# A change to a kernel

A Trainium2 kernel in raw Bass. Each change is traced through the code before it is run; then its result is given, and at the end why.

## The inputs

From the reference program:

~~~python
D_MODEL = 2048
BATCH = 1
SEQ = 256
DEPTH = 1
DEC_BATCH = 8
DEC_SEQ = 4
PAST_LEN = 2048
PAGE_SIZE = 128
CONV_WIDTH = D_MODEL // 2
CONV_K = 3
POOL_WIDTH = D_MODEL // 2
POOL_WINDOWS = (2, 4, 8, 16)
N_POOL_GROUPS = 4
POOL_GROUP = POOL_WIDTH // N_POOL_GROUPS
POOL_STATE = 15
CHUNK = 128
GMLP_WIDTH = D_MODEL // 2
GMLP_HEAD = 128
GMLP_HEADS = GMLP_WIDTH // GMLP_HEAD
N_BRANCH = 3
IN_COLS = 3 * CONV_WIDTH + POOL_WIDTH + 2 * GMLP_WIDTH + N_BRANCH * D_MODEL
N_GROUPS_MOE = 4
EXP_PER_GROUP = 4
N_EXPERTS = N_GROUPS_MOE * EXP_PER_GROUP
TOP_K = 2
D_FF_EXPERT = D_MODEL // 4
EPS = 1e-6
kernel_name = 'hybrid_conv_pool_gmlp_hmoe_step'
_drawn_inputs = setup_inputs
def setup_inputs(seed: int = 0) -> dict:
    key = jax.random.key(seed)
    ks = jax.random.split(key, 32)
    f32 = jnp.float32
    def nrm(k, shape, scale=1.0):
        return jax.random.normal(k, shape, f32) * scale
    D = D_MODEL
    return {
        'x_prompt': nrm(ks[0], (BATCH, SEQ, D)),
        'x_sample': nrm(ks[1], (DEC_BATCH, DEC_SEQ, D)),
        'c_prompt': nrm(ks[2], (BATCH, D)),
        'c_sample': nrm(ks[3], (DEC_BATCH, D)),
        'state_conv': nrm(ks[4], (DEPTH, DEC_BATCH, CONV_K - 1, CONV_WIDTH)),
        'state_pool': nrm(ks[5], (DEPTH, DEC_BATCH, POOL_STATE, POOL_WIDTH)),
        'w_ada': nrm(ks[6], (DEPTH, D, 6 * D), 0.2 * D ** -0.5),
        'b_ada': nrm(ks[7], (DEPTH, 6 * D), 0.01),
        'g_norm1': 1.0 + nrm(ks[8], (DEPTH, D), 0.05),
        'w_in': nrm(ks[9], (DEPTH, D, IN_COLS), D ** -0.5),
        'conv_w': nrm(ks[10], (DEPTH, CONV_K, CONV_WIDTH), CONV_K ** -0.5),
        'pool_w': nrm(ks[11], (DEPTH, N_POOL_GROUPS, POOL_GROUP, POOL_GROUP), POOL_GROUP ** -0.5),
        'pool_scale': 1.0 + nrm(ks[12], (DEPTH, POOL_WIDTH), 0.1),
        'g_v': 1.0 + nrm(ks[13], (DEPTH, GMLP_WIDTH), 0.05),
        'w_s': nrm(ks[14], (DEPTH, GMLP_HEADS, CHUNK, CHUNK), CHUNK ** -0.5),
        'b_s': 1.0 + nrm(ks[15], (DEPTH, GMLP_HEADS, CHUNK), 0.1),
        'w_br': nrm(ks[16], (DEPTH, N_BRANCH, CONV_WIDTH, D), CONV_WIDTH ** -0.5),
        'w_o': nrm(ks[17], (DEPTH, D, D), D ** -0.5),
        'g_norm2': 1.0 + nrm(ks[18], (DEPTH, D), 0.05),
        'w_rg': nrm(ks[19], (DEPTH, D, N_GROUPS_MOE), D ** -0.5),
        'b_rg': nrm(ks[20], (DEPTH, N_GROUPS_MOE), 0.01),
        'w_re': nrm(ks[21], (DEPTH, D, N_EXPERTS), D ** -0.5),
        'b_re': nrm(ks[22], (DEPTH, N_EXPERTS), 0.01),
        'w_gate': nrm(ks[23], (DEPTH, N_EXPERTS, D, D_FF_EXPERT), D ** -0.5),
        'w_up': nrm(ks[24], (DEPTH, N_EXPERTS, D, D_FF_EXPERT), D ** -0.5),
        'w_down': nrm(ks[25], (DEPTH, N_EXPERTS, D_FF_EXPERT, D), D_FF_EXPERT ** -0.5),
        'g_final': 1.0 + nrm(ks[26], (D,), 0.05),
    }
def setup_inputs(seed=0):
    import zlib
    import numpy as np
    out = dict(_drawn_inputs(seed))
    spreads = {}
    factors = {'b_ada': 2.971,
     'pool_scale': 4.403,
     'b_s': 4.389,
     'g_norm2': 4.323,
     'b_rg': 8.0,
     'b_re': 8.0}
    for name, (base, spread) in spreads.items():
        noise = np.random.default_rng([zlib.crc32(name.encode()), seed]).standard_normal(out[name].shape)
        drawn = base * np.exp(spread * noise) if base else spread * noise
        out[name] = __import__('jax').numpy.asarray(drawn.astype(out[name].dtype))
    for name, factor in factors.items():
        out[name] = (out[name] * factor).astype(out[name].dtype)
    return out
~~~

## The kernel

This version passes the check below. Parts that the changes do not touch are left out, as marked.

~~~python
from contextlib import ExitStack
import concourse.bass as bass
from concourse import mybir
from concourse.bass import ds
F32 = mybir.dt.float32
F32R = mybir.dt.float32r
I32 = mybir.dt.int32
ALU = mybir.AluOpType
ACT = mybir.ActivationFunctionType
AX_X = mybir.AxisListType.X
P = 128
D = 2048
KT = D // P
TP = 256
NB, NL = 8, 4
TS = NB * NL
T = TP + TS
TT = [(0, P), (P, P), (TP, TS)]
NSEQ = 1 + NB
W = D // 2
WT = W // P
NPAR = 4
PST = 15
# ... lines 24 to 35 stand in the diff
MIX_RING = 6
MIX_IT = MIX_TILES // MIX_RING
# ... lines 38 to 42 left out
C_BADA, C_G1, C_G2, C_GF, C_GV, C_PS, C_CW = 0, 96, 112, 128, 144, 152, 160
N_PAR = 184
SH1, SC1, GT1, SH2, SC2, GT2 = (KT * i for i in range(6))
class Tally:
    def __init__(self, eng, sem):
        self.eng, self.sem, self.n, self.at = eng, sem, 0, None
    def loop(self, reg, per):
        self.at, self.reg, self.per, self.k = self.n, reg, per, 0
    def end(self, count):
        assert self.k == self.per, (self.k, self.per)
# ... lines 53 to 58 stand in the diff
        else:
            self.k += 1
            self.eng.wait_ge(self.sem, self.reg * self.per + (self.at + self.k))
def build(nc, x_in, c_in, conv_in, pool_in, par_in, inv_in, w_ada, w_mix, w_gt, w_br, w_o, pool_w, w_s, b_s,
          w_r, b_r, w_gate, w_up, w_down, y_out, conv_out, pool_out, v_out):
    ctx = ExitStack()
    with ctx:
        base = (nc.sbuf_base + 31) // 32 * 32
        def at(name, off, shape, dt=F32):
            return nc.alloc_sbuf_tensor_at(name, shape, dt, offset=base + off)
        def size(shape):
            n = 4
            for s in shape[1:]:
                n *= s
            return n
        def region(off, end, *parts):
            out = []
            for name, shape, dt in parts:
                out.append(at(name, off, shape, dt))
# ... lines 78 to 83 stand in the diff
        o_y = o_h + 2 * KT * T * 4
        o_p = o_y + 3 * KT * T * 4
        o_end = 229344 - base
# ... lines 87 to 89 left out
        adaw = [at(f"adaw{k}", (36 + 8 * k) * KB, [P, 4, 512]) for k in range(2)]
        dring = [at(f"dring{k}", 8 * KB * k, [P, D]) for k in range(12)]
# ... lines 92 to 100 stand in the diff
        pps, pst = [pps0, pps1], [pst0, pst1]
        vsq, = region(o_x, o_x + 12 * KB, ("vsq", [P, WT, T], F32))
# ... lines 103 to 106 left out
        mh, ml = region(o_h, o_y, ("mh", [P, KT, T], F32R), ("ml", [P, KT, T], F32R))
# ... lines 108 to 138 stand in the diff
        x_loaded, c_loaded, par_loaded, mixpar_loaded, x1_loaded = (
            sem(n) for n in ("x_loaded", "c_loaded", "par_loaded", "mixpar_loaded", "x1_loaded"))
        slot_loaded = [sem(f"slot_loaded{k}") for k in range(12)]
# ... lines 142 to 146 left out
        pst_stored = [sem("pst_stored0"), sem("pst_stored1")]
        v_stored, conv_stored = sem("v_stored"), sem("conv_stored")
        w_used = sem("w_used")
# ... lines 150 to 176 stand in the diff
            s, h = k // 2, k % 2
# ... lines 178 to 201 left out
        def _(sp):
# ... lines 203 to 303 left out
            with sp.If(rounds > 1):
                with sp.Fori(1, rounds) as r:
                    with sp.Fori(0, NE) as n:
                        for c in range(12):
                            sp.wait_ge(moe_used, r * (12 * NE) + n * 12 + (c + 1 - 12))
# ... lines 309 to 314 stand in the diff
            sp.wait_ge(v_stored, 16)
# ... lines 316 to 318 left out
        def _(gp):
            chain = Tally(gp, pch)
            def select(m, pattern, base_, mult, op, fill):
                return gp.affine_select(out=m, in_=m, compare_op=op, fill=fill, base=base_, pattern=pattern,
# ... lines 323 to 337 stand in the diff
            select(wst[:], [[0, WT], [1, P]], 0, -1, ALU.is_ge, 0.0)
            select(bd[:], [[0, WT], [1, TS]], 0, -1, ALU.is_ge, 0.0).then_inc(masked, 1)
            def smp(ap):
                return ap[:, TP:T].rearrange("p (b l) -> p b l", l=NL)
# ... lines 342 to 409 left out
            for f in range(WT):
                gp.wait_ge(yc_ready, f + 1)
                gp.tensor_copy(ysp[:, 4 * WT + f, :], proj[:, 5 * WT + f, :]).then_inc(ycs_ready, 1)
# ... lines 413 to 418 stand in the diff
            act.sem_inc(sig_ready, 3)
            for s in from_one["scalar"]:
                act.sem_inc(s, 1)
# ... lines 422 to 433 left out
            def modulate(x, a, shift, q, n):
                act.wait_ge(h_ready, n)
                for f in (4 * q, 4 * q + 2):
                    last = act.activation(x[:, f, 0:TP], x[:, f, 0:TP], ACT.Identity, scale=a[:, f, 0:1],
                                          bias=mod[:, shift + f, 0:1])
                last.then_inc(hp_ready, 1)
# ... lines 440 to 466 left out
            for s in range(MIX_RING):
                mix_step(MIX_IT - 1, s, mix_then_gates)
                if s == 0:
                    for f in range(WT):
                        act.wait_ge(pool_mm, f + 1)
                        act.activation(proj[:, 4 * f + 2, :], bank[6 + f % 2][:, 0:T], ACT.Copy,
                                       scale=par[:, C_PS + f:C_PS + f + 1]).then_inc(yb_ready, 1)
# ... lines 474 to 479 stand in the diff
                if s >= 3:
# ... lines 481 to 494 left out
            for q in range(4):
                act.wait_ge(merged_ready, KT + 1)
                act.activation(mh[:, 4 * q:4 * q + 4, :], merged[:, 4 * q:4 * q + 4, :], ACT.Copy).then_inc(mh_ready, 1)
            with act.Fori(0, 4) as v:
                for k in range(3, 9):
# ... lines 500 to 518 stand in the diff
                    act.activation(xg[:, 4 * q:4 * q + 2, :],
# ... lines 520 to 534 left out
            act.wait_ge(rounds_ready, 1)
            rounds = act.value_load(rnd[0:1, 0:1], min_val=1, max_val=-(-T // CAP))
# ... lines 537 to 545 stand in the diff
            chain = Tally(dve, dch)
            dve.sem_inc(x1_ready, 3)
            for s in from_one["vector"]:
                dve.sem_inc(s, 1)
            def tt(out, a, b, op):
                return dve.tensor_tensor(out, a, b, op)
# ... lines 552 to 563 left out
            def smp(ap):
                return ap.rearrange("p (b l) -> p b l", l=NL)
            def seqs(ap):
                return ap[:, 1:NSEQ].unsqueeze(2).broadcast_to([P, NB, NL])
# ... lines 568 to 572 left out
            def scales(a, first, g):
                chain.link(dve.scalar_tensor_tensor(a[:], mod[:, first:first + KT, :], 1.0,
                                                    par[:, g:g + KT].unsqueeze(2).broadcast_to([P, KT, NSEQ]),
                                                    ALU.add, ALU.mult))
            def modulate(x, a, shift, q):
                sl = slice(4 * q, 4 * q + 4)
                def seqs4(ap):
                    return ap[:, :, 1:NSEQ].unsqueeze(3).broadcast_to([P, 4, NB, NL])
                xs = x[:, sl, TP:T].rearrange("p f (b l) -> p f b l", l=NL)
                chain.link(tt(xs, xs, seqs4(a[:, sl, :]), ALU.mult))
                for f in (4 * q + 1, 4 * q + 3):
                    dve.tensor_scalar(x[:, f, 0:TP], x[:, f, 0:TP], a[:, f, 0:1], mod[:, shift + f, 0:1], ALU.mult, ALU.add)
                tt(xs, xs, seqs4(mod[:, shift + 4 * q:shift + 4 * q + 4, :]), ALU.add).then_inc(h_ready, 1)
# ... lines 586 to 674 left out
            for s in range(3):
                for k in (2 * s + 3, 2 * s + 4)[:1 if s == 2 else 2]:
# ... lines 677 to 717 stand in the diff
                dve_ = dst.rearrange("p t (g j) -> p t g j", g=NG)
                return tt(dve_, col(OHG, 4).unsqueeze(3).broadcast_to([P, 3, NG, EPG]),
                          four.unsqueeze(2).broadcast_to([P, 3, NG, EPG]), ALU.mult)
# ... lines 721 to 730 stand in the diff
            chain.link(tt(col(36), col(36), col(37), ALU.mult))
# ... lines 732 to 734 left out
            chain.link(tt(col(26, 4), col(OH2, 4), wide(col(37), 4), ALU.mult))
# ... lines 736 to 762 stand in the diff
                   iota[:].unsqueeze(1).unsqueeze(1).broadcast_to([P, 3, EPG, CAP]),
# ... lines 764 to 773 stand in the diff
                                    bank[5 if q % 2 == 0 else 7].rearrange("p (a n) -> p a n", a=2)).then_inc(xg_d, 1)
                for e in range(EPG):
# ... lines 776 to 779 left out
                    tt(hid[:], sg[:], bank[1].rearrange("p (f c) -> p f c", f=FT)[:, :, CAP:2 * CAP], ALU.mult)\
                        .then_inc(hid_ready, 1)
                    dve.wait_ge(moe_used, m1 * 12)
                    dve.tensor_copy(ye[:, 512:1024], bank[3][:]).then_inc(ye_d, 1)
            rounds = dve.value_load(rnd[0:1, 0:1], min_val=1, max_val=-(-T // CAP))
# ... lines 785 to 809 stand in the diff
            for s in from_one["tensor"]:
                pe.sem_inc(s, 1)
            mm = pe.matmul
            def sums(src, n, b, q_of):
                for f in range(n):
                    if f % q_of == 0:
                        sums.quarter += 1
                        pe.wait_ge(sq_ready, sums.quarter)
                    last = mm(bank[b][:, 0:T], ones[:], src[:, f, :], start=f == 0, stop=f == n - 1)
                last.then_inc(sums_done, 1)
            sums.quarter = 0
            def ada_chunk(buf, j, loaded, value):
# ... lines 822 to 825 left out
                last.then_inc(ada_used, 1)
            def ada_select(n):
# ... lines 828 to 834 stand in the diff
            pe.wait_ge(c_loaded, 16)
# ... lines 836 to 929 left out
            with pe.Fori(0, 5) as v:
                for s in range(3):
                    pe.wait_ge(x1_ready, v * 3 + (s + 1))
# ... lines 933 to 963 stand in the diff
                for h in range(2):
                    rows = slice(64 * h, 64 * h + 64)
                    last = mm(bank[b + h][:, 0:T], ye[rows, P * j:P * j + P], sT[e_before % 2][rows, :], start=True,
                              stop=True, tile_position=(64 * h, 0))
                last.then_inc(scat_done, 1)
            def experts(i):
                pe.wait_ge(oh_ready, i + 1)
                pe.wait_ge(acc_ready, i * (8 * EPG) + 1)
                for dp in range(8):
                    b = [4, 5, 6, 7][dp % 4]
# ... lines 974 to 983 stand in the diff
                for e in range(EPG):
# ... lines 985 to 989 left out
                    for c in range(4):
# ... lines 991 to 1001 left out
                        if c == 0:
                            pe.wait_ge(ye_a, m + 1)
                            pe.wait_ge(ye_d, m + 1)
                        for j in (2 * c, 2 * c + 1):
# ... lines 1006 to 1013 stand in the diff
                    last.then_inc(tr_done, 1)
                    pe.wait_ge(hid_ready, m + 1 + 1)
                    for c in range(FT):
                        k = (c + 11) % 12
                        pe.wait_ge(slot_loaded[k], m * 16 + (16 + slot_uses(k)))
                        for b in range(2):
                            for h in range(2):
                                last = mm(bank[2 + b][CAP * h:CAP * h + CAP, :], hid[:, c, :],
# ... lines 1022 to 1032 stand in the diff
            pe.wait_ge(ye_a, rounds * NE + 1)
# ... lines 1034 to 1040 stand in the diff
    import numpy as np
    import concourse.bacc as bacc
    from concourse.bass_utils import run_bass_kernel_spmd
    (x_prompt, x_sample, c_prompt, c_sample, state_conv, state_pool, w_ada, b_ada, g_norm1, w_in, conv_w, pool_w,
     pool_scale, g_v, w_s, b_s, w_br, w_o, g_norm2, w_rg, b_rg, w_re, b_re, w_gate, w_up, w_down, g_final) = (
        np.asarray(a) for a in (
            x_prompt, x_sample, c_prompt, c_sample, state_conv, state_pool, w_ada, b_ada, g_norm1, w_in, conv_w, pool_w,
            pool_scale, g_v, w_s, b_s, w_br, w_o, g_norm2, w_rg, b_rg, w_re, b_re, w_gate, w_up, w_down, g_final))
    def tiles(a):
        return a.reshape(-1, P, *a.shape[1:]).swapaxes(0, 1)
# ... lines 1051 to 1057 left out
    inv = np.array([[1.0 / min(t + 1, 2 << g) for t in range(16)] for g in range(NPAR)], np.float32)
    inv = np.broadcast_to(inv, (P, NPAR, 16))
# ... lines 1060 to 1064 left out
    w_ot = w_o[0].reshape(KT, P, KT, P).transpose(2, 1, 0, 3)
    pw = pool_w[0].reshape(NPAR, 2, P, 2, P).transpose(2, 0, 1, 3, 4)
# ... lines 1067 to 1073 stand in the diff
    outs = {"y": (P, KT, T), "conv_state": (P, WT, 1 + NB, 2), "pool_state": (WT, P, (1 + NB) * PST), "v": (P, WT, TS)}
    nc = bacc.Bacc("TRN2", target_bir_lowering=False, num_devices=1)
# ... lines 1076 to 1085 left out
~~~

## The check

Each version is built for the chip and then run in the instruction-level simulator with its race detector on. The run must end, and the outputs must be finite and agree with the reference within bounds. A version can fail by a data race, a semaphore race, a deadlock, NaN or inf, wrong values, a read of memory that it has not written, or a refusal by the build. The simulator fills memory that was never written with NaN and refuses most reads of bytes that still belong to an earlier tile.

## Change 1, to the kernel above

~~~diff
--- before.py
+++ after.py
@@ -24,12 +24,15 @@
 HALF = 8
 NSPL = 3
 NE, EPG, NG = 16, 4, 4
+NR = NG + NE
 FF = D // 4
 FT = FF // P
 CAP = 64
+TLO_A = 1280
 EPS = 1e-6
 BIG = 3.0e38
 KB = 1024
+SQ_BEFORE = 5
 ADA1_BLOCKS = 8
 ADA_CHUNKS = 4
 MIX_TILES = 48
@@ -53,6 +56,8 @@
         self.n, self.at = self.at + self.per * count, None
     def link(self, ins):
         ins.then_inc(self.sem, 1)
+        self.after()
+    def after(self):
         if self.at is None:
             self.n += 1
             self.eng.wait_ge(self.sem, self.n)
@@ -78,6 +83,7 @@
                 off += (size(shape) + 31) // 32 * 32
             assert off <= end, (parts[0][0], off, end)
             return out
+        UNITS = [(t_, q) for q in range(4) for t_ in range(3)]
         o_m = 52 * KB
         o_s = o_m + KT * T * 4
         o_h = o_s + 2 * NSPL * HALF * P * 4 + 2 * KB
@@ -92,9 +98,9 @@
         wst, = region(48 * KB, 52 * KB, ("wst", [P, WT, P], F32))
         merged, = region(o_m, o_s, ("merged", [P, KT, T], F32))
         o_x = o_m
-        zzs, ctmp, pp, pa, pb_, pps0, pps1, pst0, pst1 = region(
+        zzs, cst, ctmp, pp, pa, pb_, pps0, pps1, pst0, pst1 = region(
             o_x, o_x + 3 * 4 * KB,
-            ("zzs", [P, WT, NB, 6], F32), ("ctmp", [P, T], F32), ("pp", [P, 16 + TP], F32),
+            ("zzs", [P, WT, NB, 6], F32), ("cst", [P, WT, 1 + NB, 2], F32), ("ctmp", [P, T], F32), ("pp", [P, 16 + TP], F32),
             ("pa", [P, 16 + TP + NB * 20], F32), ("pb_", [P, 16 + TP + NB * 20], F32),
             ("pps0", [P, NB, 20], F32), ("pps1", [P, NB, 20], F32),
             ("pst0", [P, (1 + NB) * PST], F32), ("pst1", [P, (1 + NB) * PST], F32))
@@ -108,31 +114,40 @@
         proj, = region(o_y, o_p, ("proj", [P, MIX_TILES, T], F32))
         ysp, = region(o_y, o_p, ("ysp", [P, MIX_TILES, T], F32R))
         xa, sq1 = region(o_y, o_p, ("xa", [P, KT, T], F32), ("sq1", [P, KT, T], F32))
-        x1, acc, h2 = region(o_y, o_p, ("x1", [P, KT, T], F32), ("acc", [P, KT, T], F32), ("h2", [P, KT, T], F32))
-        sq2, = region(o_y + KT * T * 4, o_p, ("sq2", [P, KT, T], F32))
-        xg, = region(o_y + 2 * KT * T * 4, o_p, ("xg", [P, KT, EPG * CAP], F32))
-        htok, ye, gus, sT0, sT1, hid, sg = region(
-            o_h, o_y, ("htok", [P, 3, D], F32), ("ye", [P, D // 2], F32), ("gus", [P, FF], F32),
-            ("sT0", [P, T], F32), ("sT1", [P, T], F32), ("hid", [P, FT, CAP], F32), ("sg", [P, FT, CAP], F32))
+        x1, = region(o_y, o_p, ("x1", [P, KT, T], F32))
+        h2, = region(o_y + 2 * KT * T * 4, o_p, ("h2", [P, KT, T], F32))
+        thi, ye, sT0, sT1, tlo_a = region(
+            o_h, o_y, ("thi", [P, 3, D], F32R), ("ye", [P, D // 2], F32), ("sT0", [P, T], F32), ("sT1", [P, T], F32),
+            ("tlo_a", [P, TLO_A], F32R))
+        sq4, = region(o_h, o_y, ("sq4", [P, KT, T], F32))
+        tlo, gus = region(o_y + KT * T * 4, o_y + 2 * KT * T * 4, ("tlo", [P, 2, D], F32R), ("gus", [P, FF], F32))
+        xg, hid, sg = region(o_y + 2 * KT * T * 4, o_p, ("xg", [P, KT, EPG * CAP], F32), ("hid", [P, FT, CAP], F32),
+                             ("sg", [P, FT, CAP], F32))
         sT = [sT0, sT1]
-        (mod, par, ident, ones, tri, iota, sel9, wr, br, valid, lg, mk, cb, rk, sc, rnd) = region(
-            o_p, o_end, ("mod", [P, 6 * KT, NSEQ], F32), ("par", [P, N_PAR], F32), ("ident", [P, P], F32),
-            ("ones", [P, P], F32), ("tri", [P, P], F32), ("iota", [P, CAP], F32), ("sel9", [P, NSEQ], F32),
-            ("wr", [P, KT, 20], F32), ("br", [P, 20], F32), ("valid", [P, 3], F32), ("lg", [P, 3, 20], F32),
+        lasting = (
+            ("wr", [P, KT, 32], F32), ("mod", [P, 6 * KT, NSEQ], F32), ("par", [P, N_PAR], F32), ("ident", [P, P], F32),
+            ("ones", [P, P], F32), ("tri", [P, P], F32), ("iota", [P, CAP], F32), ("sel", [P, NR], F32),
+            ("w4", [P, 4], F32), ("br", [P, NR], F32), ("valid", [P, 3], F32), ("lg", [P, 3, NR], F32),
             ("mk", [P, 3, NE], F32), ("cb", [P, 3, NE], F32), ("rk", [P, 3, NE], F32),
             ("sc", [P, 3, 40], F32), ("rnd", [P, 8], I32))
-        o_q = o_p + sum((size(s) + 31) // 32 * 32 for s in (
-            [P, 6 * KT, NSEQ], [P, N_PAR], [P, P], [P, P], [P, P], [P, CAP], [P, NSEQ], [P, KT, 20], [P, 20], [P, 3],
-            [P, 3, 20], [P, 3, NE], [P, 3, NE], [P, 3, NE], [P, 3, 40], [P, 8]))
+        wr, mod, par, ident, ones, tri, iota, sel, w4, br, valid, lg, mk, cb, rk, sc, rnd = region(o_p, o_end, *lasting)
+        scaled, = region(o_p, o_p + size([P, KT, 32]), ("scaled", [P, 2, 2, TS], F32))
+        o_q = o_p + sum((size(shape) + 31) // 32 * 32 for _, shape, _ in lasting)
         cT, part = region(o_q, o_end, ("cT", [P, KT, 32], F32), ("part", [P, 512], F32))
         o_q2 = o_q + 4 * KB
         a1, a2, v_var, v_rs, v_t = region(
             o_q2, o_end, ("a1", [P, KT, NSEQ], F32), ("a2", [P, KT, NSEQ], F32), ("v_var", [P, T], F32),
             ("v_rs", [P, T], F32), ("v_t", [P, T], F32))
         sig, gt = region(o_q2, o_end, ("sig", [P, 3, T], F32), ("gt", [P, 2, T], F32))
-        pw, inv, cst = region(o_q2, o_end, ("pw", [P, NPAR, 2, 2, P], F32), ("inv", [P, NPAR, 16], F32),
-                              ("cst", [P, WT, 1 + NB, 2], F32))
-        oh, gc = region(o_q, o_end, ("oh", [P, 3, EPG * CAP], F32), ("gc", [P, 3, EPG, 2, CAP], F32))
+        pw, inv = region(o_q2, o_end, ("pw", [P, NPAR, 2, 2, P], F32), ("inv", [P, NPAR, 16], F32))
+        sqs, sqt, lgp = region(o_q, o_q2, ("sqs", [P, T], F32), ("sqt", [P, T], F32), ("lgp", [P, T], F32))
+        oh, gc, tlo_b = region(o_q, o_end, ("oh", [P, 3, EPG * CAP], F32R), ("gc", [P, 3, EPG, CAP], F32),
+                               ("tlo_b", [P, D - TLO_A], F32R))
+        def rest_rows(t_, f0, n):
+            if t_ < 2:
+                return tlo[:, t_, f0:f0 + n]
+            return tlo_a[0:TS, f0:f0 + n] if f0 < TLO_A else tlo_b[0:TS, f0 - TLO_A:f0 - TLO_A + n]
+        print('FREE', o_end - o_q)
         bank = [ctx.enter_context(nc.psum_tensor(f"bank{k}", [P, 512], F32)) for k in range(8)]
         def sem(name):
             return ctx.enter_context(nc.semaphore(name))
@@ -150,27 +165,27 @@
         ada_used = sem("ada_used")
         ada_sel = sem("ada_sel")
         sums_done, pool_mm, vtr_done, mix_mm = (sem(n) for n in ("sums_done", "pool_mm", "vtr_done", "mix_mm"))
-        logits_done, htr_done, rank_done = sem("logits_done"), sem("htr_done"), sem("rank_done")
+        logit_sums, logits_done, htr_done, rank_done = (sem(n) for n in ("logit_sums", "logits_done", "htr_done", "rank_done"))
         gath_done, tr_done, st_done, scat_done, moe_used = (
             sem(n) for n in ("gath_done", "tr_done", "st_done", "scat_done", "moe_used"))
         sq_ready, std_ready, part_ready, hh_ready, hi_ready = (
             sem(n) for n in ("sq_ready", "std_ready", "part_ready", "hh_ready", "hi_ready"))
         hp_ready = sem("hp_ready")
         tile_saved = sem("tile_saved")
-        yb_ready, vtok_a, sig_ready, mh_ready, htok_a, exp_ready = (
-            sem(n) for n in ("yb_ready", "vtok_a", "sig_ready", "mh_ready", "htok_a", "exp_ready"))
+        yb_ready, vtok_a, sig_ready, mh_ready, thi_ready, exp_ready, lgp_ready = (
+            sem(n) for n in ("yb_ready", "vtok_a", "sig_ready", "mh_ready", "thi_ready", "exp_ready", "lgp_ready"))
         xg_a, gu_saved, sg_ready, st_ready, ye_a = (
             sem(n) for n in ("xg_a", "gu_saved", "sg_ready", "st_ready", "ye_a"))
-        dch, var_ready, mod_ready, h_ready, hl_ready, lo_ready = (
-            sem(n) for n in ("dch", "var_ready", "mod_ready", "h_ready", "hl_ready", "lo_ready"))
-        vn_ready, vtok_d, yc_ready, merged_ready, ml_ready, x1_ready, h2_ready, htok_d = (
-            sem(n) for n in ("vn_ready", "vtok_d", "yc_ready", "merged_ready", "ml_ready", "x1_ready", "h2_ready",
-                             "htok_d"))
-        exp_in, mk_ready, rounds_ready, oh_ready, gc_ready, xg_d, hid_ready, ye_d, acc_ready, zero_ready, y_ready = (
+        dch, var_ready, mod_ready, h_ready, hl_ready, lo_ready, rs_ready = (
+            sem(n) for n in ("dch", "var_ready", "mod_ready", "h_ready", "hl_ready", "lo_ready", "rs_ready"))
+        vn_ready, vtok_d, yc_ready, merged_ready, ml_ready, x1_ready, tlo_ready = (
+            sem(n) for n in ("vn_ready", "vtok_d", "yc_ready", "merged_ready", "ml_ready", "x1_ready", "tlo_ready"))
+        exp_in, mk_ready, rounds_ready, oh_ready, gc_ready, xg_d, hid_ready, ye_d, acc_ready, round_ready, y_ready = (
             sem(n) for n in ("exp_in", "mk_ready", "rounds_ready", "oh_ready", "gc_ready", "xg_d", "hid_ready",
-                             "ye_d", "acc_ready", "zero_ready", "y_ready"))
-        pch, consts, masked, ya_ready, d_ready, ybs_ready, ycs_ready = (
-            sem(n) for n in ("pch", "consts", "masked", "ya_ready", "d_ready", "ybs_ready", "ycs_ready"))
+                             "ye_d", "acc_ready", "round_ready", "y_ready"))
+        pch, consts, masked, ya_ready, d_ready, ybs_ready, ycs_ready, sqs_ready, hs_ready, tlp_ready, yp_ready = (
+            sem(n) for n in ("pch", "consts", "masked", "ya_ready", "d_ready", "ybs_ready", "ycs_ready", "sqs_ready",
+                             "hs_ready", "tlp_ready", "yp_ready"))
         def mix_unit(it, k):
             if k >= 2 * MIX_RING:
                 it, k = it + 1, k - 2 * MIX_RING
@@ -309,6 +324,7 @@
                             expert_load(n, c)
             for q in range(4):
                 sp.wait_ge(y_ready, q + 1)
+                sp.wait_ge(yp_ready, q + 1)
                 sp.dma_start(y_out[:, 4 * q:4 * q + 4, :], h2[:, 4 * q:4 * q + 4, :]).then_inc(stores, 16)
             sp.wait_ge(stores, 16 * 4)
             sp.wait_ge(conv_stored, 16)
@@ -323,15 +339,16 @@
                                         channel_multiplier=mult)
             gp.memset(bd[:], 0.0)
             gp.memset(ident[:], 0.0)
-            gp.memset(sel9[:], 0.0)
+            gp.memset(sel[:], 0.0)
             gp.memset(tri[:], 1.0)
             gp.memset(valid[:], 1.0)
             chain.link(gp.memset(ones[:], 1.0))
             select(ident[:], [[-1, P]], 0, 1, ALU.not_equal, 1.0)
             for q in range(4):
-                chain.link(select(sel9[:], [[-1, NSEQ]], -32 * q, 1, ALU.not_equal, 1.0))
+                chain.link(select(sel[:], [[-1, NR]], -32 * q, 1, ALU.not_equal, 1.0))
             select(tri[:], [[1, P]], 0, -1, ALU.is_gt, 0.0)
             select(valid[:, 2:3], [[0, 1]], TS, -1, ALU.is_gt, 0.0)
+            gp.iota(w4[:], [[-1, 4]], base=4, channel_multiplier=0, allow_small_or_imprecise_dtypes=True)
             gp.iota(iota[:], [[1, CAP]], base=0, channel_multiplier=0,
                     allow_small_or_imprecise_dtypes=True).then_inc(consts, 1)
             gp.wait_ge(mixpar_loaded, 16 * (5 + NB))
@@ -413,6 +430,53 @@
                 gp.wait_ge(ycs_ready, 2 * f + 1)
                 gp.tensor_tensor(ysp[:, 5 * WT + f, :], proj[:, 5 * WT + f, :],
                                  ysp[:, 4 * WT + f, :].bitcast(F32), ALU.subtract).then_inc(ycs_ready, 1)
+            def add_squares(src, f, sq):
+                if f == 0:
+                    chain.link(gp.tensor_tensor(sqs[:], src, src, ALU.mult))
+                    return
+                chain.link(gp.tensor_tensor(sq, src, src, ALU.mult))
+                last = gp.tensor_tensor(sqs[:], sqs[:], sq, ALU.add)
+                chain.link(last) if f < KT - 1 else last.then_inc(sqs_ready, 1)
+            gp.wait_ge(ada_sel, ADA1_BLOCKS + KT + 1)
+            for f in range(KT):
+                gp.wait_ge(x1_ready, 3 + f + 1)
+                add_squares(x1[:, f, :], f, sqt[:])
+            gp.wait_ge(rs_ready, 1)
+            hs = h2[:, :, TP:T]
+            gp.tensor_tensor(hs, x1[:, :, TP:T], v_rs[:, TP:T].unsqueeze(1).broadcast_to([P, KT, TS]), ALU.mult)\
+                .then_inc(hs_ready, 1)
+            hs4 = hs.rearrange("p f (b l) -> p f b l", l=NL)
+            for k, by in enumerate((a2[:], mod[:, SH2:SH2 + KT, :])):
+                gp.wait_ge(hs_ready, k + 1)
+                gp.tensor_tensor(hs4, hs4, by[:, :, 1:NSEQ].unsqueeze(3).broadcast_to([P, KT, NB, NL]),
+                                 (ALU.mult, ALU.add)[k]).then_inc(hs_ready, 1)
+            for u in range(1, 12, 2):
+                t_, q = UNITS[u]
+                n = TT[t_][1]
+                piece = ye[0:n, 512 * (u // 2 % 2):512 * (u // 2 % 2) + 512]
+                gp.wait_ge(thi_ready, u + 1)
+                gp.tensor_copy(thi[0:n, t_, 512 * q:512 * q + 512], piece).then_inc(tlp_ready, 1)
+                gp.wait_ge(tlp_ready, u)
+                for f in (0, 256):
+                    f0 = 512 * q + f
+                    last = gp.tensor_tensor(rest_rows(t_, f0, 256), piece[:, f:f + 256],
+                                            thi[0:n, t_, f0:f0 + 256].bitcast(F32), ALU.subtract)
+                last.then_inc(tlp_ready, 1)
+            gp.wait_ge(tlp_ready, 12)
+            gp.memset(ye[:], 0.0).then_inc(tlp_ready, 1)
+            for j in range(8):
+                gp.wait_ge(sq_ready, SQ_BEFORE + 2 * j + 2)
+                if j == 0:
+                    chain.link(gp.tensor_tensor(sqs[:], sq4[:, 0, :], sq4[:, 8, :], ALU.add))
+                    continue
+                chain.link(gp.tensor_tensor(sqs[:], sqs[:], sq4[:, j, :], ALU.add))
+                last = gp.tensor_tensor(sqs[:], sqs[:], sq4[:, 8 + j, :], ALU.add)
+                chain.link(last) if j < 7 else last.then_inc(sqs_ready, 1)
+            for f in range(3, KT, 4):
+                chain.link(gp.tensor_scalar(h2[:, f, :], x1[:, f, :], par[:, C_GF + f:C_GF + f + 1], 0.0, ALU.mult, ALU.add))
+            gp.wait_ge(rs_ready, 2)
+            for f in range(3, KT, 4):
+                gp.tensor_tensor(h2[:, f, :], h2[:, f, :], v_rs[:], ALU.mult).then_inc(yp_ready, 1)
         @block.scalar
         def _(act):
             act.sem_inc(tile_saved, MIX_RING)
@@ -474,6 +538,7 @@
                     act.wait_ge(d_ready, WT)
                     for k in range(2):
                         act.wait_ge(pst_stored[k], 16 * WT // 2)
+                    act.wait_ge(conv_stored, 16)
                     act.activation(vsq[:], proj[:, 4 * WT:5 * WT, :], ACT.Square).then_inc(sq_ready, 1)
                 if s == 1:
                     root(2)
@@ -500,19 +565,31 @@
                     split_hi(wo_unit(v, k))
             for k in range(3, 8):
                 split_hi(wo_unit(4, k))
-            for q in range(4):
-                act.wait_ge(x1_ready, 3 + 4 * (q + 1))
-                act.activation(sq2[:, 4 * q:4 * q + 4, :], x1[:, 4 * q:4 * q + 4, :], ACT.Square).then_inc(sq_ready, 1)
             root(3)
-            for q in range(4):
-                modulate(h2, a2, SH2, q, 4 + q + 1)
-            for u in range(0, 12, 2):
+            for f in range(KT):
+                act.wait_ge(h_ready, 4 + f + 1)
+                act.activation(h2[:, f, 0:TP], h2[:, f, 0:TP], ACT.Identity, bias=mod[:, SH2 + f, 0:1])\
+                    .then_inc(hp_ready, 1)
+            act.wait_ge(logit_sums, 1)
+            act.activation(lgp[:], bank[1][:, 0:T], ACT.Copy).then_inc(lgp_ready, 1)
+            def take(u):
+                t_, q = UNITS[u]
+                n = TT[t_][1]
                 act.wait_ge(htr_done, u + 1)
-                n = TT[u // 4][1]
-                act.activation(htok[0:n, u // 4, 512 * (u % 4):512 * (u % 4) + 512], bank[2 + u % 2][0:n, :],
-                               ACT.Copy).then_inc(htok_a, 1)
+                b = bank[2 + u % 6]
+                if u % 2 == 0:
+                    last = act.activation(thi[0:n, t_, 512 * q:512 * q + 512], b[0:n, :], ACT.Copy)
+                else:
+                    if u >= 5:
+                        act.wait_ge(tlp_ready, u - 3)
+                    last = act.activation(ye[0:n, 512 * (u // 2 % 2):512 * (u // 2 % 2) + 512], b[0:n, :], ACT.Copy)
+                last.then_inc(thi_ready, 1)
+            for u in range(7):
+                take(u)
             act.wait_ge(exp_in, 1)
             act.activation(sc[:, :, 31:36], sc[:, :, 26:31], ACT.Exp).then_inc(exp_ready, 1)
+            for u in range(7, 12):
+                take(u)
             def experts(i):
                 for q in range(4):
                     act.wait_ge(gath_done, i * 8 + (2 * q + 1) + 1)
@@ -537,9 +614,10 @@
             with act.Fori(0, rounds) as r:
                 with act.Fori(0, NG) as g:
                     experts(r * NG + g)
-            for q in range(4):
-                act.wait_ge(h2_ready, q + 1)
-                act.activation(sq2[:, 4 * q:4 * q + 4, :], x1[:, 4 * q:4 * q + 4, :], ACT.Square).then_inc(sq_ready, 1)
+            for j in range(8):
+                act.wait_ge(acc_ready, rounds * (8 * NE) + (j + 2))
+                for f in (j, 8 + j):
+                    act.activation(sq4[:, f, :], x1[:, f, :], ACT.Square).then_inc(sq_ready, 1)
             root(4)
         @block.vector
         def _(dve):
@@ -677,41 +755,43 @@
                     split_lo(wo_unit(4, k))
                 save_x1(4, s)
             save_x1(5, 0)
+            scales(a2, SC2, C_G2)
             dve.wait_ge(sums_done, 3)
             rsqrt(bank[0][:, 0:T], D, 3)
-            scales(a2, SC2, C_G2)
-            chain.link(tt(h2[:], x1[:], v_rs[:].unsqueeze(1).broadcast_to([P, KT, T]), ALU.mult))
-            for q in range(4):
-                modulate(h2, a2, SH2, q)
-            for u in range(1, 12, 2):
-                dve.wait_ge(htr_done, u + 1)
-                n = TT[u // 4][1]
-                dve.tensor_copy(htok[0:n, u // 4, 512 * (u % 4):512 * (u % 4) + 512], bank[3][0:n, :]).then_inc(htok_d, 1)
-            dve.memset(ye[:], 0.0)
+            dve.sem_inc(rs_ready, 1)
+            for f in range(KT):
+                dve.scalar_tensor_tensor(h2[:, f, 0:TP], x1[:, f, 0:TP], a2[:, f, 0:1], v_rs[:, 0:TP], ALU.mult,
+                                         ALU.mult).then_inc(h_ready, 1)
+            def rest(u):
+                t_, q = UNITS[u]
+                n = TT[t_][1]
+                dve.wait_ge(thi_ready, u + 1)
+                for f in (0, 256):
+                    f0 = 512 * q + f
+                    last = tt(rest_rows(t_, f0, 256), bank[2 + u % 6][0:n, f:f + 256],
+                              thi[0:n, t_, f0:f0 + 256].bitcast(F32), ALU.subtract)
+                last.then_inc(tlo_ready, 1)
             dve.memset(sT[1][:], 0.0)
             chain.link(dve.memset(lg[:], 0.0))
+            rest(0)
             dve.wait_ge(logits_done, 1)
             for t_, (_, n) in enumerate(TT):
-                last = tt(lg[0:n, t_, :], bank[1][0:n, 32 * t_:32 * t_ + 20], br[0:n, :], ALU.add)
+                last = tt(lg[0:n, t_, :], bank[0][0:n, 32 * t_:32 * t_ + NR], br[0:n, :], ALU.add)
             chain.link(last)
             def col(a, n=1):
                 return sc[:, :, a:a + n]
             def wide(ap, n):
                 return ap.broadcast_to([P, 3, n])
-            def first_of(eq, one, taken):
-                chain.link(dve.tensor_copy(col(one), col(eq)))
-                chain.link(dve.tensor_copy(col(taken), col(eq)))
-                for j in range(1, 4):
-                    chain.link(tt(col(one + j), col(eq + j), col(taken), ALU.is_gt))
-                    chain.link(tt(col(taken), col(taken), col(eq + j), ALU.max))
             def reduce(out, src, op):
                 chain.link(dve.tensor_reduce(out, src, AX_X, op))
-            def top_of(src, m, eq, one, taken):
+            def top_of(src, m, eq, one, w):
                 reduce(col(m), src, ALU.max)
                 chain.link(tt(col(eq, 4), src, wide(col(m), 4), ALU.is_equal))
-                first_of(eq, one, taken)
-            G_MAX, EQ, OHG, TAKEN, SEL, M1, OH1, M2, OH2 = 0, 1, 5, 9, 10, 14, 15, 19, 20
-            top_of(lg[:, :, 0:4], G_MAX, EQ, OHG, TAKEN)
+                chain.link(tt(col(eq, 4), col(eq, 4), w4[:].unsqueeze(1).broadcast_to([P, 3, 4]), ALU.mult))
+                reduce(col(w), col(eq, 4), ALU.max)
+                chain.link(tt(col(one, 4), col(eq, 4), wide(col(w), 4), ALU.is_equal))
+            G_MAX, EQ, OHG, FIRST, SEL, M1, OH1, M2, OH2 = 0, 1, 5, 9, 10, 14, 15, 19, 20
+            top_of(lg[:, :, 0:4], G_MAX, EQ, OHG, FIRST)
             chain.link(tt(col(26, 4), lg[:, :, 0:4], wide(col(G_MAX), 4), ALU.subtract))
             by_group = mk[:].rearrange("p t (g j) -> p t g j", g=NG)
             def spread(dst, four):
@@ -721,10 +801,11 @@
             chain.link(tt(by_group, lg[:, :, 4:20].rearrange("p t (g j) -> p t g j", g=NG),
                           col(OHG, 4).unsqueeze(3).broadcast_to([P, 3, NG, EPG]), ALU.mult))
             reduce(col(SEL, 4), by_group.rearrange("p t g j -> p t j g"), ALU.add)
-            top_of(col(SEL, 4), M1, EQ, OH1, TAKEN)
+            top_of(col(SEL, 4), M1, EQ, OH1, FIRST)
             chain.link(dve.scalar_tensor_tensor(col(SEL, 4), col(OH1, 4), -BIG, col(SEL, 4), ALU.mult, ALU.add))
-            top_of(col(SEL, 4), M2, EQ, OH2, TAKEN)
+            top_of(col(SEL, 4), M2, EQ, OH2, FIRST)
             tt(col(30), col(M2), col(M1), ALU.subtract).then_inc(exp_in, 1)
+            rest(2)
             dve.wait_ge(exp_ready, 1)
             reduce(col(36), col(31, 4), ALU.add)
             chain.link(dve.tensor_scalar(col(37), col(35), 1.0, None, ALU.add))
@@ -736,27 +817,38 @@
             chain.link(tt(col(EQ, 4), col(EQ, 4), col(26, 4), ALU.add))
             chain.link(tt(col(OH1, 4), col(OH1, 4), col(OH2, 4), ALU.add))
             chain.link(tt(col(OHG, 4), col(OHG, 4), valid[:].unsqueeze(2).broadcast_to([P, 3, 4]), ALU.mult))
+            spread(mk[:], col(OH1, 4)).then_inc(mk_ready, 1)
             chain.link(spread(cb[:], col(EQ, 4)))
-            spread(mk[:], col(OH1, 4)).then_inc(mk_ready, 1)
+            rest(4)
+            rest(6)
             dve.wait_ge(rank_done, 1)
             chain.link(dve.scalar_tensor_tensor(rk[:], bank[1][:, 0:3 * NE].rearrange("p (t e) -> p t e", e=NE), 1.0,
                                                 mk[:], ALU.add, ALU.mult))
             chain.link(dve.tensor_scalar(rk[:], rk[:], -1.0, None, ALU.add))
-            chain.link(dve.tensor_reduce(sc[:, 0, 0:1], bank[1][:, 64:64 + NE], AX_X, ALU.max))
-            chain.link(dve.tensor_scalar(sc[:, 0, 1:6], iota[:, 0:5], float(CAP), None, ALU.mult))
+            chain.link(dve.tensor_reduce(sc[:, 0, 8:8 + NE], bank[1][:, 64:64 + 3 * NE].rearrange(
+                "p (t e) -> p e t", e=NE), AX_X, ALU.add))
+            dve.tensor_scalar(sc[:, 0, 1:6], iota[:, 0:5], float(CAP), None, ALU.mult)
+            chain.link(dve.tensor_reduce(sc[:, 0, 0:1], sc[:, 0, 8:8 + NE], AX_X, ALU.max))
             chain.link(tt(sc[:, 0, 1:6], sc[:, 0, 0:1].broadcast_to([P, 5]), sc[:, 0, 1:6], ALU.is_gt))
             chain.link(dve.tensor_reduce(sc[:, 0, 6:7], sc[:, 0, 1:6], AX_X, ALU.add))
             dve.tensor_copy(rnd[:, 0:1], sc[:, 0, 6:7]).then_inc(rounds_ready, 1)
-            dve.memset(acc[:], 0.0).then_inc(zero_ready, 1)
-            dve.wait_ge(zero_ready, 1)
+            rest(8)
+            rest(10)
             def save_scat(j, total):
                 dve.wait_ge(scat_done, total + (j + 1))
                 b = 4 + 2 * (j % 2)
-                pair = acc[:].rearrange("p (h j) t -> p h j t", h=2)[:, :, j, :]
                 for h in range(2):
-                    last = tt(pair[:, h, :], bank[b + h][:, 0:T], pair[:, h, :], ALU.add)
-                last.then_inc(acc_ready, 1)
+                    last = tt(smp(scaled[:, j % 2, h, :]), smp(bank[b + h][:, TP:T]), seqs(mod[:, GT2 + 8 * h + j, :]), ALU.mult)
+                last.then_inc(dch, 1)
+                for h in range(2):
+                    f = 8 * h + j
+                    dve.scalar_tensor_tensor(x1[:, f, 0:TP], bank[b + h][:, 0:TP], mod[:, GT2 + f, 0:1], x1[:, f, 0:TP],
+                                             ALU.mult, ALU.add)
+                chain.after()
+                tt(x1[:].rearrange("p (h j) t -> p h j t", h=2)[:, :, j, TP:T],
+                   x1[:].rearrange("p (h j) t -> p h j t", h=2)[:, :, j, TP:T], scaled[:, j % 2], ALU.add).then_inc(acc_ready, 1)
             def experts(i, g):
+                chain.loop(i, 8 * EPG)
                 four = ds(g * EPG, EPG)
                 dve.wait_ge(gath_done, i * 8 + 1)
                 tt(oh[:].rearrange("p t (e c) -> p t e c", e=EPG),
@@ -764,10 +856,8 @@
                    rk[:, :, four].unsqueeze(3).broadcast_to([P, 3, EPG, CAP]), ALU.is_equal).then_inc(oh_ready, 1)
                 dve.wait_ge(oh_ready, i + 1)
                 dve.wait_ge(st_done, i * EPG + 1)
-                for c in range(2):
-                    last = tt(gc[:, :, :, c, :], oh[:].rearrange("p t (e c) -> p t e c", e=EPG),
-                              cb[:, :, four].unsqueeze(3).broadcast_to([P, 3, EPG, CAP]), ALU.mult)
-                last.then_inc(gc_ready, 1)
+                tt(gc[:], oh[:].bitcast(F32).rearrange("p t (e c) -> p t e c", e=EPG),
+                   cb[:, :, four].unsqueeze(3).broadcast_to([P, 3, EPG, CAP]), ALU.mult).then_inc(gc_ready, 1)
                 for q in range(4):
                     dve.wait_ge(gath_done, i * 8 + (2 * q + 2) + 1)
                     dve.tensor_copy(xg[:, 4 * q + 2:4 * q + 4, :],
@@ -785,25 +875,19 @@
             with dve.Fori(0, rounds) as r:
                 with dve.Fori(0, NG) as g:
                     experts(r * NG + g, g)
-                dve.tensor_scalar(rk[:], rk[:], -float(CAP), None, ALU.add).then_inc(zero_ready, 1)
-                dve.wait_ge(zero_ready, r + 2)
+                dve.tensor_scalar(rk[:], rk[:], -float(CAP), None, ALU.add).then_inc(round_ready, 1)
+                dve.wait_ge(round_ready, r + 1)
+            chain.loop(rounds, 8 * EPG * NG)
             for j in range(8):
                 save_scat(j, rounds * (8 * NE))
-            dve.wait_ge(acc_ready, rounds * (8 * NE) + 8 + 1)
-            for q in range(4):
-                for f in range(4 * q, 4 * q + 4):
-                    dve.scalar_tensor_tensor(x1[:, f, 0:TP], acc[:, f, 0:TP], mod[:, GT2 + f, 0:1], x1[:, f, 0:TP],
-                                             ALU.mult, ALU.add)
-                    chain.link(tt(smp(acc[:, f, TP:T]), smp(acc[:, f, TP:T]), seqs(mod[:, GT2 + f, :]), ALU.mult))
-                    last = tt(x1[:, f, TP:T], x1[:, f, TP:T], acc[:, f, TP:T], ALU.add)
-                last.then_inc(h2_ready, 1)
             dve.wait_ge(sums_done, 4)
             rsqrt(bank[0][:, 0:T], D, 4)
-            for f in range(KT):
-                last = dve.scalar_tensor_tensor(h2[:, f, :], x1[:, f, :], par[:, C_GF + f:C_GF + f + 1], v_rs[:],
-                                                ALU.mult, ALU.mult)
-                if f % 4 == 3:
-                    last.then_inc(y_ready, 1)
+            dve.sem_inc(rs_ready, 1)
+            for q in range(4):
+                for f in range(4 * q, 4 * q + 3):
+                    last = dve.scalar_tensor_tensor(h2[:, f, :], x1[:, f, :], par[:, C_GF + f:C_GF + f + 1], v_rs[:],
+                                                    ALU.mult, ALU.mult)
+                last.then_inc(y_ready, 1)
         @block.tensor
         def _(pe):
             pe.sem_inc(w_used, NSPL)
@@ -828,7 +912,7 @@
                 pe.wait_ge(part_ready, n + 1 + 1)
                 pe.wait_ge(mod_ready, n + 1)
                 for c in range(4):
-                    last = mm(bank[7][:, NSEQ * c:NSEQ * c + NSEQ], part[:, P * c:P * c + P], sel9[:], start=True, stop=True)
+                    last = mm(bank[7][:, NSEQ * c:NSEQ * c + NSEQ], part[:, P * c:P * c + P], sel[:, 0:NSEQ], start=True, stop=True)
                 last.then_inc(ada_sel, 1)
             pe.wait_ge(consts, 1)
             sums(sq1, KT, 0, 4)
@@ -933,31 +1017,42 @@
                     tile(wo_unit, v, 2 * s, s, mh, ml)
             pe.wait_ge(x1_ready, 16)
             tile(wo_unit, 5, 0, 0, mh, ml)
-            pe.wait_ge(x1_ready, 19)
-            sums(sq2, KT, 0, 4)
-            pe.wait_ge(h_ready, 8)
-            pe.wait_ge(hp_ready, 8)
+            pe.wait_ge(sqs_ready, 1)
+            mm(bank[0][:, 0:T], ones[:], sqs[:], start=True, stop=True).then_inc(sums_done, 1)
+            def logits(q):
+                for c in range(4):
+                    pe.wait_ge(hp_ready, 4 + 4 * q + c + 1)
+                    last = mm(bank[1][32 * c:32 * c + 32, 0:T], wr[:, 4 * q + c, :], h2[:, 4 * q + c, :], start=q == 0,
+                              stop=q == 3, tile_position=(0, 32 * c))
+                if q == 3:
+                    last.then_inc(logit_sums, 1)
+            def turn(units):
+                for u in units:
+                    t_, q = UNITS[u]
+                    c0, n = TT[t_]
+                    if u >= 6:
+                        pe.wait_ge(*((thi_ready, u - 5) if u % 2 else (tlo_ready, u // 2 - 2)))
+                    for f in range(4):
+                        last = mm(bank[2 + u % 6][0:n, P * f:P * f + P], h2[:, 4 * q + f, c0:c0 + n], ident[:],
+                                  start=True, stop=True)
+                    last.then_inc(htr_done, 1)
+            pe.wait_ge(hs_ready, 3)
+            for q in range(4):
+                logits(q)
+                if q in (1, 2):
+                    turn(range(3 * q - 3, 3 * q))
+            pe.wait_ge(lgp_ready, 1)
             for t_, (c0, n) in enumerate(TT):
-                for k in range(KT):
-                    last = mm(bank[1][0:n, 32 * t_:32 * t_ + 20], h2[:, k, c0:c0 + n], wr[:, k, :], start=k == 0,
-                              stop=k == KT - 1)
+                last = mm(bank[0][0:n, 32 * t_:32 * t_ + NR], lgp[:, c0:c0 + n], sel[:], start=True, stop=True)
             last.then_inc(logits_done, 1)
-            for u in range(12):
-                c0, n = TT[u // 4]
-                if u >= 2:
-                    pe.wait_ge(htok_d if u % 2 else htok_a, u // 2)
-                for f in range(4):
-                    last = mm(bank[2 + u % 2][0:n, P * f:P * f + P], h2[:, 4 * (u % 4) + f, c0:c0 + n], ident[:],
-                              start=True, stop=True)
-                last.then_inc(htr_done, 1)
+            turn(range(6, 12))
             pe.wait_ge(mk_ready, 1)
-            for t_ in range(3):
-                for s in range(t_ + 1):
-                    mm(bank[1][:, NE * t_:NE * t_ + NE], tri[:] if s == t_ else ones[:], mk[:, s, :], start=s == 0,
-                       stop=s == t_)
-            for s in range(3):
-                last = mm(bank[1][:, 64:64 + NE], ones[:], mk[:, s, :], start=s == 0, stop=s == 2)
-            last.then_inc(rank_done, 1)
+            marks = mk[:].rearrange("p t e -> p (t e)")
+            mm(bank[1][:, 0:3 * NE], tri[:], marks, start=True, stop=False)
+            mm(bank[1][:, NE:3 * NE].rearrange("p (t e) -> p t e", e=NE), ones[:],
+               mk[:, 0:1, :].broadcast_to([P, 2, NE]), start=False, stop=False)
+            mm(bank[1][:, 2 * NE:3 * NE], ones[:], mk[:, 1, :], start=False, stop=True)
+            mm(bank[1][:, 64:64 + 3 * NE], ones[:], marks, start=True, stop=True).then_inc(rank_done, 1)
             def scatter(j, e_before, total):
                 b = 4 + 2 * (j % 2)
                 pe.wait_ge(acc_ready, total + max(j - 1, 0) + 1)
@@ -974,10 +1069,12 @@
                     if dp >= 4:
                         pe.wait_ge(xg_d if dp % 2 else xg_a, i * 4 + (dp // 2 - 1))
                     for d in range(2):
+                        f0 = P * (2 * dp + d)
                         for t_, (_, n) in enumerate(TT):
-                            last = mm(bank[b][:, 256 * d:256 * d + 256],
-                                      htok[0:n, t_, P * (2 * dp + d):P * (2 * dp + d) + P], oh[0:n, t_, :],
-                                      start=t_ == 0, stop=t_ == 2)
+                            mm(bank[b][:, 256 * d:256 * d + 256], thi[0:n, t_, f0:f0 + P], oh[0:n, t_, :],
+                               start=t_ == 0, stop=False)
+                            last = mm(bank[b][:, 256 * d:256 * d + 256], rest_rows(t_, f0, P), oh[0:n, t_, :],
+                                      start=False, stop=t_ == 2)
                     last.then_inc(gath_done, 1)
                 pe.wait_ge(xg_a, i * 4 + 4)
                 pe.wait_ge(xg_d, i * 4 + 4)
@@ -1006,8 +1103,9 @@
                             scatter(j, e + 1, m * 8)
                     pe.wait_ge(gu_saved, m + 1)
                     for t_, (c0, n) in enumerate(TT):
-                        last = mm(bank[0][:, c0:c0 + n], gc[0:n, t_, e].rearrange("p d c -> p (d c)"), ident[0:n, 0:n],
-                                  start=True, stop=True)
+                        for h in range(2):
+                            last = mm(bank[0][CAP * h:CAP * h + CAP, c0:c0 + n], gc[0:n, t_, e], ident[0:n, 0:n],
+                                      start=True, stop=True, tile_position=(0, CAP * h))
                     last.then_inc(st_done, 1)
                     for f in range(FT):
                         last = mm(bank[1][:, P * f:P * f + P], gus[:, P * f:P * f + P], ident[:], start=True, stop=True)
@@ -1022,11 +1120,11 @@
                                           dring[k][:, 1024 * h + 512 * b:1024 * h + 512 * b + 512], start=c == 0,
                                           stop=c == FT - 1, tile_position=(0, CAP * h))
                         last.then_inc(moe_used, 1)
-            pe.wait_ge(htok_a, 6)
-            pe.wait_ge(htok_d, 6)
+            pe.wait_ge(thi_ready, 12)
+            pe.wait_ge(tlo_ready, 6)
+            pe.wait_ge(tlp_ready, 13)
             pe.wait_ge(rounds_ready, 1)
             rounds = pe.value_load(rnd[0:1, 0:1], min_val=1, max_val=-(-T // CAP))
-            pe.wait_ge(zero_ready, 1)
             with pe.Fori(0, rounds) as r:
                 with pe.Fori(0, NG) as g:
                     experts(r * NG + g)
@@ -1034,7 +1132,8 @@
             pe.wait_ge(ye_d, rounds * NE + 1)
             for j in range(8):
                 scatter(j, NE - 1, rounds * (8 * NE))
-            sums(sq2, KT, 0, 4)
+            pe.wait_ge(sqs_ready, 2)
+            mm(bank[0][:, 0:T], ones[:], sqs[:], start=True, stop=True).then_inc(sums_done, 1)
 def kernel(x_prompt, x_sample, c_prompt, c_sample, state_conv, state_pool, w_ada, b_ada, g_norm1, w_in,
            conv_w, pool_w, pool_scale, g_v, w_s, b_s, w_br, w_o, g_norm2, w_rg, b_rg, w_re, b_re,
            w_gate, w_up, w_down, g_final):
@@ -1067,7 +1166,7 @@
     arrays = {
         "x": tiles(x), "c": tiles(c), "conv": conv, "pool": pool, "params": params, "inv": inv, "w_ada": w_ada[0],
         "w_mix": w_mix, "w_gt": w_gt, "w_br": w_brt, "w_o": w_ot, "pool_w": pw, "w_s": w_s[0].transpose(2, 0, 1),
-        "b_s": b_s[0], "w_r": tiles(np.concatenate([w_rg[0], w_re[0]], axis=1)),
+        "b_s": b_s[0], "w_r": tiles(np.pad(np.concatenate([w_rg[0], w_re[0]], axis=1), ((0, 0), (0, 32 - NR)))),
         "b_r": np.concatenate([b_rg[0], b_re[0]]), "w_gate": w_gate[0], "w_up": w_up[0], "w_down": w_down[0],
     }
     arrays = {f"in_{k}": np.ascontiguousarray(a) for k, a in arrays.items()}
~~~

### Trace

1. The diff, hunk by hunk.
   - Constants: `NR`=20, `TLO_A`=1280, `SQ_BEFORE`=5. `Tally.after` is split out of `link`.
   - Layout: `cst` joins `zzs`. `thi`, `tlo`, `tlo_a`, `tlo_b` replace `htok`. `acc` and `sq2` go; `sq4`, `sqs`, `sqt`, `lgp`, `scaled`, `w4` come. `wr` is 32 wide.
   - Semaphores: `zero_ready`, `h2_ready`, `htok_*` are replaced.
   - SP: a `yp_ready` wait.
   - Pool: `sel`, `w4`, squares, sample columns of `h2`, odd units, a quarter of y.
   - Scalar: a `conv_stored` wait, the `h2` bias, `lgp`, `take`, `sq4`.
   - Vector: `rest`, a new `top_of`, round count, `save_scat` straight into `x1`.
   - TensorE: column-tiled logits, six-bank `turn`, fused rank, split gather, doubled gc transpose, final sum.
   - Host: `w_r` padded to 32.

2. Space. `o_h`..`o_y` is 36864 bytes; 24576+4096+1152+1152+5120 = 36096 fits. `tlo`+`gus` is 16384+2048 = 18432, an exact fit. `xg`+`hid`+`sg` is 16384+1024+1024 = 18432, exact. The `zzs` group totals 10176 of 12288. The lasting group is now 9632 bytes, so `o_q` = 190464+9632 = 200096. The tightest tail is `pw`+`inv`: 200096+4096+8448 = 212640, which needs base ≤ 16704. The earlier layout ended at 212384, needing base ≤ 16960. The base is not printed; with the 16 KiB descriptor scratch the Trainium skill gives (the SBUF page), base 16384 leaves 320 bytes. It closes unless the base carries further constants.

3. Do overlays free their bytes first? `sqs`/`sqt` cover `cT`/`part`; Pool waits `ada_sel` 8+16+1, the last of 24 selects with a start of one. `tlo_b` covers offsets 6144–9216 from `o_q`, which includes `v_rs` at 6400. It is written by units 8 and 11, whose transposes follow `logits`, hence `hs_ready` 3 and every `hp_ready`; all readers of `v_rs` are done. `gc` covers `a2`, which has the same readers. `scaled` covers the start of `wr`, read last before `logits_done`. `sq4` covers `thi`; its first write follows the last gather through `acc_ready`, and it stops at 18432, short of `ye` at 24576.

4. Is the sample part of `h2` ordered? Vector writes `0:TP`, Pool writes `TP:T`. `rsqrt` ends in a form that Vector formerly read next, so the `sem_inc(rs_ready)` after it follows a waited result; the deciding lines are left out. Pool steps `hs_ready` 1, 2, 3 with waits 1 and 2. TensorE waits for 3. Scalar waits `h_ready` 4+f+1 after the first modulate's four, and TensorE waits `hp_ready` 4+4q+c+1. Counts agree for f=0, 7 and 15.

5. Are the logits right? Tile c accumulates k=c, 4+c, 8+c, 12+c into partitions 32c..32c+31, each with `start` at q=0. The Trainium skill (PSUM page) clears bits per bank and quadrant, so the four groups are independent. `sel` has ones at p = r+32q with r<20, so the second matmul adds the four partials; padded rows are multiplied by zero. Bank 1 is copied by Scalar before rank rewrites it, under `lgp_ready`.

6. Can the transposes deadlock? Units run u=3q+t. TensorE issues 0–2, 3–5, then logit sums, then 6–11. u=6 needs `tlo_ready` 1, and `rest(0)` precedes Vector's `logits_done` wait. Scalar takes 0–6 before Exp; take(5) needs `tlp_ready` 2, given by Pool's u=1. u=8 needs `rest(2)`, ahead of `exp_ready`. u=10 needs `rest(4)`, after `exp_ready`, whose Exp needs only take(6) and `exp_in`, which Vector raises ahead of `rest(2)`. u=7, 9, 11 need `thi_ready` 2, 4, 6. Rank comes after u=11 and `mk_ready`, while Vector has done `rest(4)` and `rest(6)`. No cycle. Each bank is rewritten only after its last reader: Vector for even u, Scalar for odd u.

7. Pool's halves: `tlp_ready` reaches 2 after u=1, 4 after u=3, 12 after u=11; the inner waits are 1, 3, …, 11. `ye` halves alternate, and take(7) waits 4 before refilling the half of u=3. Pool reads only SBUF. The memset makes 13, which TensorE awaits before the dummy scatter. `thi` is complete at `tlp_ready` 12, `tlo` at `tlp_ready` 12 and `tlo_ready` 6. Row 2 splits at 1280, a multiple of 256 and 128, so no piece crosses.

8. Routing: `w4` is 4, 3, 2, 1, so the maximum of the masked weights marks the first winner, and zeros never equal it. Rank: tri over 48 columns, then mk0 added to tiles 1 and 2, then mk1 to tile 2, all on set bits. The second `start` at column 64 clears bits, not data. Columns 0–31 end with `stop` false; the skill says `last_mm` has no effect. Counts sum three tiles, and `sc` columns 8–23 are dead by then because `cb` and `mk` finished before.

9. Is the scatter accounting right? Per i there are 32 `dch` increments, each followed by `after`, so the wait is i·32+at+k. After the loops `chain.loop(rounds, 128)` keeps the same `at`, and later links continue k. `acc_ready` starts at 1; Scalar waits rounds·128+j+2, exactly the final scatter j. `scaled` slot j%2 is reused at j+2, whose scatter waits for `acc_ready` of j. GT2 index 8h+j equals f, and both `x1` parts are updated before the increment.

10. The gather pairs F32R with F32R on both sides; `oh` is written as F32R and read back by bitcast. The doubled gc transpose writes partitions 64h with M=64, matching the column tile, with ident 32×32 for the last tile.

11. The end: `sq_ready` is 5 before (four quarters plus vsq), and Pool awaits 5+2j+2. Vector writes f=4q..4q+2, Pool 4q+3; SP waits for both. `xg`, `hid` and `sg` are dead when Pool writes `h2`.

12. Can `conv_stored` 16 stall Scalar? The store's place on its queue is left out. Nothing printed makes it depend on vsq, and the wait covers the moved `cst` against vsq.

13. Weighing: no fault follows from the printed lines. The riskiest new access is Scalar's refill of `ye` for odd units, closed by `act.wait_ge(tlp_ready, u - 3)`. Remaining doubts are the base and the unseen store. The forecast is a pass.

Verdict before the run: it passes the check (chance of passing: 77 in 100).

### Result

The version failed with a data race.

~~~text
RaceCondition: Single-core race (core 0)
READ(rnd_137) without proper synchronization with prior op WRITE(rnd_137) which is DVE instruction #573, but this READ is only synchronized with DVE instructions through #572.
Prior Instruction I-2819 : DVE TensorCopy wait:S[dch]>=132 out=[dt.int32@rnd_137_set:[[8, 128], [1, 1]]] in=[dt.float32@sc_136_set+6:[[120, 128], [1, 1]]]  update:S[rounds_ready]++1
Current Instruction I-2827 : DVE TensorLoad out=[R[DVE_tmp_load_rnd_137_2826]] in=[dt.int32@rnd_137_set:[[8, 1], [1, 1]]] 
~~~

## Trying a fix

The message names a Vector load of `rnd` into a register. It is ordered only behind Vector instruction #572, while the `tensor_copy` that writes `rnd` is #573. That copy's own `dch` wait for 132 covers the reduction before it, and its only increment is `rounds_ready`, which Vector never waits for. Before the change, the memset of `acc` followed the copy and raised `zero_ready`, and `dve.wait_ge(zero_ready, 1)` thereby covered the copy as well. The change removed both lines. `rest(8)` and `rest(10)` wait only for `thi_ready`, raised by Scalar at units 8 and 10, neither of which depends on the copy. A repair must make Vector wait for the copy's completion before `dve.value_load`; `rounds_ready` already signals it. Waiting directly before the load leaves both rests free to run first. TensorE's other use of `zero_ready`, for `sT[1]`, is covered by `tlo_ready` 6.

~~~diff
--- before.py
+++ after.py
@@ -872,4 +872,5 @@
                     dve.wait_ge(moe_used, m1 * 12)
                     dve.tensor_copy(ye[:, 512:1024], bank[3][:]).then_inc(ye_d, 1)
+            dve.wait_ge(rounds_ready, 1)
             rounds = dve.value_load(rnd[0:1, 0:1], min_val=1, max_val=-(-T // CAP))
             with dve.Fori(0, rounds) as r:
~~~

The copy raises `rounds_ready` from 0 to 1, and TensorE and Scalar already wait for that count, so Vector's wait is met by its own earlier instruction and cannot deadlock. No count and no byte of space changes. What remains is a fault that this one hid: the expert loop with its new `chain.loop` counts, the split gather and the final sum were not yet cleared by the run. The printed counts agree there, so a pass is likely. Chance of passing: 83 in 100.

The patched version passed the check.

The run confirms that `dve.wait_ge(rounds_ready, 1)` orders Vector's load after the copy and that nothing hidden behind it fails this check; the patched version was not run on a chip. It cures the fault and adds only the order that the load needs. Vector's move into the expert loop now waits for the copy, while `rest(8)` and `rest(10)` stay unheld. No part of the change is given up.

## Why change 1 failed

The deciding rule comes from the message: program order on Vector does not order a register load after an earlier Vector write. The load needs an explicit drain on Vector, or a wait that is met only after the write has completed: by the increment of the write or of a later Vector compute instruction, directly or through another engine that waited for it. Before the change, the wait on the increment of the memset of `acc` protected it.

Harm on a chip is unclear. The Trainium skill (VectorE page) says that the DRAIN does not make a same-engine read-after-write safe, but its measured stale reads vanish with one intervening Vector instruction. Four stand between here, and those reads were made by compute instructions, not by a register load. A stale count on the chip: not run.

The trace in hindsight. Step 1 says "`zero_ready`, `h2_ready`, `htok_*` are replaced", and no later step lists the waits that went with the removed memset. Step 6 follows `rest` only as far as `rest(6)` by name, and only for the transpose cycle, and step 8 follows the round count no further than its sum. Neither asks who orders `value_load` on Vector.

No step mentions `rounds_ready` or its readers. TensorE's `pe.wait_ge(rounds_ready, 1)` stays before its load, while Vector had no such line until the patched version. The new `round_ready` wait sits inside the loop, after the load.

Step 13's "no fault follows from the printed lines" is therefore false, since the copy, the deleted wait and the load are all printed. It also ranked the wrong access: it named the refill of `ye`, whose wait does hold.

To carry over. When a change deletes an instruction together with the wait on its semaphore, list every earlier read and write on that engine that the wait also covered. Then find, for each later access that conflicts with one of them, a register load included, what still orders it.
